# A change to a kernel

A Trainium2 kernel in raw Bass for eight cores. Each change is traced through the code before it is run; then its result is given, and at the end why.

## The inputs

From the reference program:

~~~python
D_MODEL = 4096
BATCH = 4
SEQ = 2048
DEPTH = 1
DEC_BATCH = 128
DEC_SEQ = 4
PAST_LEN = 16384
PAGE_SIZE = 128
N_MEM = 256
D_POOL = 3 * D_MODEL // 8
D_CONV = 3 * D_MODEL // 8
D_XATTN = D_MODEL - D_POOL - D_CONV
N_XHEADS = 4
XHEAD_DIM = D_XATTN // N_XHEADS
POOL_WINDOWS = (2, 4, 8, 16)
N_POOL_GROUPS = len(POOL_WINDOWS)
POOL_GROUP = D_POOL // N_POOL_GROUPS
POOL_STATE = max(POOL_WINDOWS) - 1
CONV_WIDTH = 31
CONV_STATE = CONV_WIDTH - 1
D_IN = 2 * D_POOL + 3 * D_CONV + 2 * D_XATTN
EPS = 1e-6
kernel_name = "pool_conv_memory_hybrid_step"
def setup_inputs(seed: int = 0) -> dict:
    key = jax.random.key(seed)
    ks = jax.random.split(key, 24)
    f32 = jnp.float32
    nrm = lambda k, shape, scale: jax.random.normal(k, shape, f32) * scale
    return {
        "x_prompt": nrm(ks[0], (BATCH, SEQ, D_MODEL), 1.0),
        "mem_prompt": nrm(ks[1], (BATCH, N_MEM, D_MODEL), 1.0),
        "x_sample": nrm(ks[2], (DEC_BATCH, DEC_SEQ, D_MODEL), 1.0),
        "cache_mem_k": nrm(ks[3], (DEPTH, DEC_BATCH, N_MEM, N_XHEADS, XHEAD_DIM), 1.0),
        "cache_mem_v": nrm(ks[4], (DEPTH, DEC_BATCH, N_MEM, N_XHEADS, XHEAD_DIM), 1.0),
        "state_pool": nrm(ks[5], (DEPTH, DEC_BATCH, POOL_STATE, D_POOL), 1.0),
        "state_conv": nrm(ks[6], (DEPTH, DEC_BATCH, CONV_STATE, D_CONV), 0.5),
        "norm_g": 1.0 + nrm(ks[7], (DEPTH, D_MODEL), 0.02),
        "mem_norm_g": 1.0 + nrm(ks[8], (DEPTH, D_MODEL), 0.02),
        "w_in": nrm(ks[9], (DEPTH, D_MODEL, D_IN), D_MODEL ** -0.5),
        "w_mem_k": nrm(ks[10], (DEPTH, D_MODEL, D_XATTN), D_MODEL ** -0.5),
        "w_mem_v": nrm(ks[11], (DEPTH, D_MODEL, D_XATTN), D_MODEL ** -0.5),
        "w_pool": nrm(ks[12], (DEPTH, N_POOL_GROUPS, POOL_GROUP, POOL_GROUP), POOL_GROUP ** -0.5),
        "pool_scale": 1.0 + nrm(ks[13], (DEPTH, D_POOL), 0.02),
        "w_dw": nrm(ks[14], (DEPTH, CONV_WIDTH, D_CONV), CONV_WIDTH ** -0.5),
        "b_dw": nrm(ks[15], (DEPTH, D_CONV), 0.01),
        "conv_ln_g": 1.0 + nrm(ks[16], (DEPTH, D_CONV), 0.02),
        "conv_ln_b": nrm(ks[17], (DEPTH, D_CONV), 0.01),
        "w_pw": nrm(ks[18], (DEPTH, D_CONV, D_CONV), D_CONV ** -0.5),
        "w_out": nrm(ks[19], (DEPTH, D_MODEL, D_MODEL), D_MODEL ** -0.5),
        "final_norm_g": 1.0 + nrm(ks[20], (D_MODEL,), 0.02),
    }
~~~

## The kernel

This version passes the check below. Parts that the changes do not touch are left out, as marked.

~~~python
import contextlib
import collections
import numpy as np
import concourse.bass as bass
import concourse.mybir as mybir
from concourse.bass_utils import run_bass_kernel_spmd
F32 = mybir.dt.float32
BF16 = mybir.dt.bfloat16
AF = mybir.ActivationFunctionType
ALU = mybir.AluOpType
AX = mybir.AxisListType
NCORES = 8
D = 4096
NPR = 1024
NH = 32
NS = 64
NT = NPR + NH + NS
W = NPR + NS
EPS = 1e-6
POOLW = (2, 4, 8, 16)
C_G, C_MG, C_PSC, C_BDW, C_LNG, C_LNB, C_WDW, C_INV, C_END = 0, 32, 64, 76, 88, 100, 112, 484, 548
# ... lines 22 to 38 left out
    ("u", 9, (8,), 291), ("gg", 10, (), 294), ("vv", 10, (), 304), ("u", 10, (), 309), ("u", 11, (), 313), ("ga", 9, (), 316),
    ("ga", 10, (9,), 325), ("gg", 11, (10,), 334), ("vv", 11, (), 343), ("ga", 11, (), 348), ("mix", 11, (), 348),
    ("q", 0, (), 356), ("q", 1, (), 366), ("q", 2, (), 376), ("q", 3, (), 384), ("q", 4, (), 384), ("st", 0, (), 384),
    ("q", 5, (), 384), ("q", 6, (), 384), ("q", 7, (), 384),
)
SCORES = [("s", j // 3) if j % 3 == 1 else ("p", j - (j + 1) // 3) for j in range(12)]
# ... lines 45 to 51 stand in the diff
FINISH = {PLACE[7, t] + (1 if t < 7 else 0): t for t in range(8)}
FINISH[PLACE[7, 9]] = 8
FT = (0, 1, 2, 3, 4, 5, 6)
WO_AT = (10, 11, 12, 0, 1, 2, 3, 4, 5, 6, 7, 8, 9, 10, 0, 1, 2, 3, 4, 5, 6, 8, 9, 10, 7, 0, 1, 2, 3, 4, 5, 6)
WO_ORDER = tuple(range(20)) + (20, 21, 24, 22, 23, 25, 26, 27, 28, 29, 30, 31)
# ... lines 57 to 60 left out
        self.sem, self.known, self.by = sem, known, by
        self.n, self.found = 0, {}
    def up(self, *name):
        assert not name or name not in self.found or self.by > 1, name
        self.n += self.by
        self.found[name] = self.n
        return self.by
    def at(self, *name):
        return self.by if self.known is None else self.known[name]
def build_program(known=None):
    nc = bass.Bass("TRN2", target_bir_lowering=False)
    def din(name, shape):
        return nc.dram_tensor(name, list(shape), F32, kind="ExternalInput").ap()
    def dout(name, shape):
        return nc.dram_tensor(name, list(shape), F32, kind="ExternalOutput").ap()
# ... lines 76 to 91 left out
    y_d = dout("y", [W, D])
# ... lines 93 to 98 left out
    with contextlib.ExitStack() as st:
        ntile = [0]
        def at(name, off, shape, dt):
            ntile[0] += 1
            size = int(np.prod(shape)) * (4 if dt is F32 else 2)
            assert off % 32 == 0 and BASE + off + size <= TOP, (name, off, size, TOP - BASE)
            return nc.alloc_sbuf_tensor_at("%s_%d" % (name, ntile[0]), [128] + list(shape), dt, offset=BASE + off)
        HT = at("HT", 0, [32, NT], BF16)
        HTS = 32 * NT * 2
# ... lines 108 to 110 left out
        IDB = at("IDB", o + 2208, [128], BF16)
        NST = at("NST", o + 2720, [36], F32)
        R = o + 2880
        R_SS = R + 26112
# ... lines 115 to 117 left out
        R_EA = R + 99200
# ... lines 119 to 126 left out
        EU = at("EU", R_AT, [EUW], F32)
        TW = [at("TW", R_AT + 5440 * (1 + i), [EUW], F32) for i in range(2)]
        SGt = at("SGt", R_AT + 10880, [W], F32)
        PL = [at("PL", R_AT + 16320 + 2176 * i, [W], BF16) for i in range(3)]
        WP = at("WP", R_AT + 22848, [3, 384], BF16)
# ... lines 132 to 136 left out
        HM = at("HM", R_YB + 21760, [32, 256], BF16)
        KST = [at("KST", R_END, [256], F32), at("KST", R_YB + 38144, [256], F32)]
        XT = [at("XT", R, [D], F32), at("XT", R + 16384, [D], F32), at("XT", R_AT + 512, [D], F32)]
        XN = [at("XN", R_YB + 4352, [D], BF16), at("XN", R_YB + 13056, [D], BF16)]
# ... lines 141 to 143 left out
        QC = at("QC", R + 78336, [1, W], BF16)
        Q = [QA[:, c, :] for c in range(5)] + [QB[:, 0, :], QB[:, 1, :], QC[:, 0, :]]
        MU = at("MU", R_EA, [W], F32)
        RS = at("RS", R_EA + 4352, [W], F32)
        ONF = at("ONF", R_END, [128], F32)
        LNX = [at("LNX", R_SS + 2176 * LN_ORDER.index(j), [W], BF16) for j in range(12)]
        CCB = [at("CCB", R + 52224 + 2176 * j, [W], BF16) for j in range(12)]
        c_off = [R + 80512] + [R_Q + 2176 * c for c in range(5)] + [R_HI, R_LO]
        CCC = [at("CCC", c_off[c], [W], BF16) for c in range(8)]
        SGB = at("SGB", R + 82688, [W], F32)
        KT = at("KT", R_EA, [8, 256], BF16)
        PB = at("PB", R_EA + 4096, [4, 256], BF16)
# ... lines 156 to 158 left out
        VB = at("VB", R_SS, [2, 1024], BF16)
        SGC = [at("SGC", R_SS + 4096 + 4352 * i, [W], F32) for i in range(2)]
        w_off = [8192 * i for i in range(8)] + [R_SS + 8192 * i for i in range(3)] + [HTS, HTS + 8192]
        WO = [at("wo", off, [8, 512], BF16) for off in w_off]
        XY = [at("XY", off, [512], F32) for off in [R_EA + 2048 * i for i in range(4)] + [R + 82688, R + 84736, 65536, 67584]]
        JK = at("JK", 65536 + 4096, [512], BF16)
        SSQ = at("SSQ", 65536 + 5120, [9, 8], F32)
        SP2 = at("SP2", 65536 + 5568, [8], F32)
        R2 = at("R2", 65536 + 5440, [32], F32)
        MH = at("MH", R + 112256, [128], F32)
        YF = [at("YF", R_SS + 4096 * i, [1024], F32) for i in range(6)]
        FG = at("FG", HTS, [D], F32)
        YC = [at("YC", HTS + 16384 + 4096 * i, [1024], F32) for i in range(2)]
        YQ = [at("YQ", off, [512], F32) for off in (R + 78336, R - 2880)]
        CC = CCA + CCB + CCC
        PZ = [st.enter_context(nc.psum_tensor("pz%d" % i, [128, 1024], F32)) for i in range(3)]
        PS = [st.enter_context(nc.psum_tensor("ps%d" % i, [128, 512], F32)) for i in range(2)]
        PZ16 = [t.bitcast(BF16) for t in PZ]
        PS16 = [t.bitcast(BF16) for t in PS]
        PO = [PZ[i // 2][:, (i % 2) * 512:(i % 2) * 512 + 512] for i in range(6)] + [PS[i][:, :] for i in range(2)]
        TB = [(PZ16[b // 2][:, (b % 2) * 1024:(b % 2) * 1024 + 1024] if b < 6 else PS16[b - 6][:, 0:1024])
              .rearrange("p (k n) -> p k n", k=8) for b in range(8)]
        counts = {}
        def count(name, by):
            counts[name] = Count(st.enter_context(nc.semaphore(name)), None if known is None else known[name], by)
            return counts[name]
        pe, act, dve = count("pe_done", 1), count("act_done", 1), count("dve_done", 1)
        consts_in, ident_in = [count("consts_in%d" % i, 16) for i in range(2)], count("ident_in", 16)
        x_in = [count("x_in%d" % i, 16) for i in range(3)]
        w_loaded = [count("w_in%d" % i, 16) for i in range(NSLOT)]
        wp_in, kt_in, vb_in, fg_in = (count(n, 16) for n in ("wp_in", "kt_in", "vb_in", "fg_in"))
        esa_in, eus_in = count("esa_in", 16), count("eus_in", 16)
        css_out, pss_out, psp_out = count("css_out", 16), count("pss_out", 16), count("psp_out", 16)
        csp_out = [count("csp_out%d" % i, 16) for i in range(2)]
        kst_out = [count("kst_out%d" % i, 16) for i in range(2)]
        y_parked = [count("y_parked%d" % i, 16) for i in range(3)]
        y_back = [count("y_back%d" % i, 16) for i in range(3)]
        wo_in = [count("wo_in%d" % i, 16) for i in range(13)]
        xr_in = [count("xr_in%d" % i, 16) for i in range(8)]
# ... lines 198 to 204 stand in the diff
        last_z, last_s = [None] * 3, [None] * 2
        jobs = []
        def hold(job, z=None, s=None):
            jobs.append(job)
            if z is not None:
# ... lines 210 to 250 left out
        after = {}
        def note(what):
            after.setdefault(len(LOADS) - 1 + NSLOT, []).append(what)
        for kind, i, mixes, _ in MAIN:
            if kind == "k":
                LOADS += [("mk", 2 * i + h) for h in range(2)]
            elif kind == "v":
                LOADS += [("mv", 4 * i + h) for h in range(4)]
            elif kind in FIRST:
# ... lines 260 to 276 left out
        holder = dict(enumerate(po_before))
        queue = collections.deque(sorted(range(8), key=lambda i: jobs.index(po_before[i])))
        bank, bank_before = [], []
        for n, bt in enumerate(ORDER):
            bank.append(queue.popleft())
            bank_before.append(holder[bank[n]])
            holder[bank[n]] = n
            if bt not in HELD:
                queue.append(bank[n])
        def home(n):
            b, t = ORDER[n]
            if (b, t) in HELD:
                return PO[bank[n]]
            if (b, t) not in KEPT:
                return XY[n % 8][:]
            return YC[b // 2][:, 512 * (b % 2):512 * (b % 2) + 512] if b < 4 else YQ[b - 4][:]
        def col(c):
            return CS[:, c:c + 1]
        TILES = [(x_d[128 * i:min(NT, 128 * i + 128), :], min(NT - 128 * i, 128)) for i in range(9)]
        TILES += [(mem_d[0:128, :], 128), (mem_d[128:256, :], 128)]
        SEGS = ((0, 512), (512, 1024), (1024, W))
# ... lines 298 to 303 stand in the diff
                n = LOAD[what]
                tensor.wait_ge(w_loaded[n % NSLOT].sem, w_loaded[n % NSLOT].at(n))
                return slots[n % NSLOT][0:128, 0:k * (2048 // k if k != 12 else 128)].rearrange("p (k n) -> p k n", k=k)
            def z_free(job):
                b = z_before[job]
# ... lines 309 to 316 left out
            def transposes(i, half, banks):
                rows = TILES[i][1]
# ... lines 319 to 323 left out
                for q, b in zip(qs, banks):
                    if 0 < i < 9:
                        tensor.wait_ge(dve.sem, dve.at("ht", i - 1, q))
                    elif i >= 9 and half == 1:
                        tensor.wait_ge(dve.sem, dve.at("ht", i, q + 2))
                    for k in range(8):
                        kc = q * 8 + k
                        ins = tensor.transpose(out=TB[b][:, k, 0:rows], in_=XN[i % 2][0:rows, kc * 128:(kc + 1) * 128],
                                               identity=IDB[0:rows, 0:rows])
                    ins.then_inc(pe.sem, pe.up("tr", i, q))
            def piece(kind, u, p, half):
                view = slot_view(("in", 2 * FIRST[kind] + half), 16)
                tensor.wait_ge(dve.sem, dve.at("ht", 2 * p + 1, 1))
                for k in range(16):
                    kc = half * 16 + k
                    ins = tensor.matmul(PZ[u][:, p * 256:p * 256 + 256], lhsT=view[:, k, :], rhs=HT[:, kc, p * 256:p * 256 + 256],
                                        start=kc == 0, stop=kc == 31)
                return ins
            def unit(kind, i, middle=None):
# ... lines 343 to 345 left out
                for half in range(2):
                    what = ("in", 2 * (FIRST[kind] + i) + half)
                    view = slot_view(what, 16)
                    for k in range(16):
# ... lines 350 to 356 left out
                        for sg, c in todo:
                            if sg < 2:
                                ins = tensor.matmul(PZ[z][:, sg * 512:sg * 512 + 512], lhsT=view[:, c % 16, :],
                                                    rhs=HT[:, c, sg * 512:sg * 512 + 512], start=c == 0, stop=c == 31)
                            else:
                                ins = tensor.matmul(PS[s][:, 0:NT - lo], lhsT=view[:, c % 16, :], rhs=HT[:, c, lo:NT],
                                                    start=c == 0, stop=c == 31)
                    ins.then_inc(pe.sem, pe.up("used", LOAD[what]))
            def mix(j):
# ... lines 366 to 371 left out
                for cc in range(3):
                    for sg, (a, b) in enumerate(SEGS):
                        out = PZ[z][:, a:b] if sg < 2 else PS[s][:, 0:NS]
                        ins = tensor.matmul(out, lhsT=WP[:, cc, dj * 128:(dj + 1) * 128], rhs=PL[cc][:, a:b], start=cc == 0, stop=cc == 2)
                ins.then_inc(pe.sem, pe.up("mix", j))
            def k_unit(c):
                z = zs["k", c]
                z_free(("k", c))
                for half in range(2):
                    view = slot_view(("mk", 2 * c + half), 16)
                    for k in range(16):
                        kc = half * 16 + k
                        ins = tensor.matmul(PZ[z][:, 0:256], lhsT=view[:, k, :], rhs=HM[:, kc, :], start=kc == 0, stop=kc == 31)
                    ins.then_inc(pe.sem, pe.up("used", LOAD["mk", 2 * c + half]))
            def v_unit(v):
                z = zs["v", v]
                z_free(("v", v))
                for q in range(4):
                    view = slot_view(("mv", 4 * v + q), 8)
                    for k in range(8):
                        kc = q * 8 + k
                        for m in range(2):
                            ins = tensor.matmul(PZ[z][:, m * 512:m * 512 + 256], lhsT=HM[:, kc, m * 128:(m + 1) * 128],
                                                rhs=view[:, k, :], start=kc == 0, stop=kc == 31)
                    ins.then_inc(pe.sem, pe.up("used", LOAD["mv", 4 * v + q]))
            def stats():
                tensor.wait_ge(dve.sem, dve.at("ones"))
                for n, src in enumerate((SS, QS)):
# ... lines 400 to 402 left out
                    for sg, (a, b) in enumerate(SEGS):
                        out = PZ[z][:, a:b] if sg < 2 else PS[s][:, 0:NS]
                        ins = tensor.matmul(out, lhsT=ONF[:], rhs=src[:, a:b], start=True, stop=True)
                    ins.then_inc(pe.sem, pe.up("st", n))
            def probs_transposed(j):
# ... lines 408 to 411 left out
                for h in range(4):
                    for mc in range(2):
                        ins = tensor.transpose(out=tv[:, 2 * h + mc, :], in_=PB[:, h, mc * 128:(mc + 1) * 128], identity=IDB[:])
                ins.then_inc(pe.sem, pe.up("tr2", j))
            def scores(j):
# ... lines 417 to 420 left out
                if kind == "p":
# ... lines 422 to 424 left out
                    for h in range(4):
                        for ec in range(2):
                            c = 2 * h + ec
                            ins = tensor.matmul(PZ[z][:, h * 256:(h + 1) * 256], lhsT=Q[c][:, i * 128:(i + 1) * 128], rhs=KT[:, c, :],
# ... lines 429 to 432 left out
                for h in range(4):
                    for ec in range(2):
                        c = 2 * h + ec
                        for jj in range(4):
                            s_ = 4 * i + jj
                            w0 = NPR + (4 * s_ if s_ < 8 else 4 * s_ - 28)
                            ins = tensor.matmul(PZ[z][32 * jj:32 * jj + 32, h * 256:(h + 1) * 256], lhsT=Q[c][:, w0:w0 + 32],
# ... lines 440 to 444 left out
            def pv_sample(q, h):
# ... lines 446 to 449 left out
                for jj in range(2 * h, 2 * h + 2):
                    s_ = 4 * q + jj
                    view = slot_view(("cv", s_), 2)
                    for c in range(8):
                        for mc in range(2):
                            o_ = c * 16 + 4 * jj - 8 * h
                            ins = tensor.matmul(PZ[z][:, o_:o_ + 4], lhsT=view[:, mc, c * 128:(c + 1) * 128],
                                                rhs=PTS[:, 2 * (c // 2) + mc, 4 * s_:4 * s_ + 4], start=mc == 0, stop=mc == 1)
                    ins.then_inc(pe.sem, pe.up("used", LOAD["cv", s_]))
            def pv_prompt(c):
# ... lines 460 to 462 left out
                for mc in range(2):
                    for sg in range(2):
                        ins = tensor.matmul(PZ[z][:, sg * 512:(sg + 1) * 512], lhsT=VB[:, mc, c * 128:(c + 1) * 128],
# ... lines 466 to 477 left out
            for u, kind in enumerate(("gg", "vv")):
                for half in range(2):
                    what = ("in", 2 * FIRST[kind] + half)
                    view = slot_view(what, 16)
                    for k in range(16):
                        kc = half * 16 + k
                        ins = tensor.matmul(PS[u][:, 0:NT - NPR], lhsT=view[:, k, :], rhs=HT[:, kc, NPR:NT], start=kc == 0, stop=kc == 31)
# ... lines 485 to 513 left out
            for j in range(12):
# ... lines 515 to 523 left out
                for kc in range(12):
                    for sg, (a, b) in enumerate(SEGS):
                        out = PZ[z][:, a:b] if sg < 2 else PS[s][:, 0:NS]
                        ins = tensor.matmul(out, lhsT=view[:, kc, :], rhs=LNX[kc][:, a:b], start=kc == 0, stop=kc == 11)
                ins.then_inc(pe.sem, pe.up("used", LOAD["pw", j]))
# ... lines 529 to 542 left out
            def quarters(n, b, t, qs):
                to = OT[t][0]
                for q in qs:
# ... lines 546 to 549 left out
                    for k in range(8):
                        kc = 8 * q + k
                        ins = tensor.matmul(PO[bank[n]], lhsT=CC[kc][:, to:to + 128], rhs=WO[WO_AT[k_]][:, k, :],
                                            start=kc == 0, stop=kc == 31)
                    if t == 7 and b < 6 and b % 2:
                        ins.then_inc(pe.sem, pe.up("wo", k_))
                    elif q == 3:
                        ins.then_inc(pe.sem, pe.up("y", n))
                if t == 7 and b < 6 and b % 2:
                    pe.found["y", n] = pe.n
            def bank_free(n):
                before = bank_before[n]
                if isinstance(before, int):
                    tensor.wait_ge(dve.sem, dve.at("yt", before))
# ... lines 564 to 566 left out
            for n, (b, t) in enumerate(ORDER):
                if n != 1:
                    bank_free(n)
                if t == 9:
                    for q in range(4):
# ... lines 572 to 574 left out
                        for k in range(8):
                            kc = 8 * q + k
                            for h in range(2):
                                ins = tensor.matmul(PO[bank[n]][64 * h:64 * h + 64, :], lhsT=CC[kc][:, NPR:W],
                                                    rhs=WO[WO_AT[4 * (b - 1 + h) + q]][:, k, :], start=kc == 0, stop=kc == 31)
                        ins.then_inc(pe.sem, pe.up("wo", 4 * (b - 1) + q))
                    pe.found["y", n] = pe.n
                elif n == 0:
                    quarters(0, 0, 0, (0, 1, 2))
                    bank_free(1)
                    quarters(1, 0, 1, (0, 1, 2))
                    quarters(0, 0, 0, (3,))
                elif n == 1:
# ... lines 588 to 595 stand in the diff
                rows, xt, xn = TILES[i][1], XT[i % 3], XN[i % 2]
                scalar.wait_ge(x_in[i % 3].sem, x_in[i % 3].at(i))
                if i >= 2:
                    scalar.wait_ge(pe.sem, pe.at("tr", i - 2, 1))
                scalar.activation(out=xn[0:rows, :], in_=xt[0:rows, :], func=AF.Square,
                                  accum_out=NST[0:rows, i:i + 1]).then_inc(act.sem, act.up("xsq", i))
                scalar.wait_ge(act.sem, act.n)
                scalar.activation(out=NST[0:rows, 12 + i:13 + i], in_=NST[0:rows, i:i + 1], func=AF.Sqrt, scale=1.0 / D,
                                  bias=EPS).then_inc(act.sem, act.up("rms", i))
                scalar.wait_ge(dve.sem, dve.at("rstd", i))
                scalar.activation(out=xn[0:rows, 0:2048], in_=xt[0:rows, 0:2048], func=AF.Copy,
                                  scale=NST[0:rows, 24 + i:25 + i]).then_inc(act.sem, act.up("xn", i))
# ... lines 608 to 637 left out
            def take_ga(j):
# ... lines 639 to 641 left out
                scalar.activation(out=SGt[:, NPR:W], in_=PS[s][:, 0:NS], func=AF.Silu).then_inc(act.sem, act.up("s", ("ga", j)))
# ... lines 643 to 680 left out
            def take_probs(j):
# ... lines 682 to 693 left out
                for k in range(8):
                    ins = scalar.copy(out=dv[:, k], in_=sv[:, k])
# ... lines 696 to 709 left out
            for kind, i, _, steps in MAIN:
# ... lines 711 to 725 left out
                elif kind == "q":
                    if i == 5:
                        scalar.wait_ge(dve.sem, dve.at("var"))
                        scalar.activation(out=RS[:], in_=RS[:], func=AF.Sqrt, scale=1.0, bias=EPS).then_inc(act.sem, act.up("std"))
# ... lines 730 to 738 left out
            for j in range(12):
# ... lines 740 to 743 left out
                scalar.activation(out=SGB[:, NPR:W], in_=PS[s][:, 0:NS], func=AF.Silu).then_inc(act.sem, act.up("s", ("gb", j)))
# ... lines 745 to 750 left out
            for c in range(8):
# ... lines 752 to 755 left out
                scalar.activation(out=SGC[b][:, NPR:W], in_=PS[s][:, 0:NS], func=AF.Silu).then_inc(act.sem, act.up("s", ("gc", c)))
# ... lines 757 to 760 left out
            def finish(n):
# ... lines 762 to 764 left out
                if t < 8:
                    scalar.wait_ge(dve.sem, dve.at("sum", t))
                    squares = R2[:, t:t + 1]
                else:
                    scalar.wait_ge(pe.sem, pe.at("halves"))
                    squares = PO[queue[0]][:, 0:1]
                scalar.activation(out=R2[:, 10 + t:11 + t], in_=squares, func=AF.Sqrt, scale=1.0 / D, bias=EPS).then_inc(
                    act.sem, act.up("rms2", t))
                rs = R2[:, 20 + t:21 + t]
                if t == 7:
                    scalar.wait_ge(dve.sem, dve.at("rstd2", t))
                    for i, (y, c0) in enumerate(((YQ[0][:], 2048), (YQ[1][:], 2560), (home(PLACE[6, 7]), 3072))):
                        scalar.activation(out=y, in_=y, func=AF.Copy, scale=rs).then_inc(act.sem, act.up())
                        scalar.wait_ge(act.sem, act.n)
                        scalar.dma_start(out=y_d[896:1024, c0:c0 + 512], in_=y).then_inc(last_out[i].sem, last_out[i].up(0))
# ... lines 780 to 793 stand in the diff
                if n:
                    scalar.wait_ge(act.sem, act.at("ysq", n - 1))
                if t == 9:
                    c = b // 2
                    scalar.activation(out=JK[:], in_=yt, func=AF.Square, accum_out=SP2[:, c:c + 1]).then_inc(act.sem, act.up("ysq", n))
                    finish(n)
                    continue
                scalar.activation(out=JK[:], in_=yt, func=AF.Square, accum_out=SSQ[:, t, b:b + 1]).then_inc(act.sem, act.up("ysq", n))
                finish(n)
        def vector_program():
            vector = nc.vector
            def take_transposed(i, half, banks):
                rows = TILES[i][1]
                dst, gcol, c0 = (HT, C_G, 128 * i) if i < 9 else (HM, C_MG, (i - 9) * 128)
                for q, b in zip(TH[half][0], banks):
                    vector.wait_ge(pe.sem, pe.at("tr", i, q))
                    vector.tensor_tensor(
                        out=dst[:, q * 8:(q + 1) * 8, c0:c0 + rows], in0=TB[b][:, :, 0:rows],
                        in1=CS[:, gcol + q * 8:gcol + q * 8 + 8][:, :, None].broadcast_to([128, 8, rows]), op=ALU.mult).then_inc(
                        dve.sem, dve.up("ht", i, q))
            def norm(i):
                rows = TILES[i][1]
                vector.wait_ge(act.sem, act.at("rms", i))
                vector.reciprocal(out=NST[0:rows, 24 + i:25 + i], in_=NST[0:rows, 12 + i:13 + i]).then_inc(dve.sem, dve.up("rstd", i))
                vector.wait_ge(dve.sem, dve.n)
                vector.tensor_scalar(out=XN[i % 2][0:rows, 2048:4096], in0=XT[i % 3][0:rows, 2048:4096], scalar1=NST[0:rows, 24 + i:25 + i],
                                     scalar2=None, op0=ALU.mult).then_inc(dve.sem, dve.up("xn", i))
            def unit_done(kind, i):
                vector.wait_ge(pe.sem, pe.at("used", LOAD["in", 2 * (FIRST[kind] + i) + 1]))
            def take_vv(j):
# ... lines 824 to 826 left out
                vector.tensor_tensor(out=EA[b][:, 0:NH], in0=PS[s][:, 0:NH], in1=EA[b][:, 0:NH], op=ALU.mult).then_inc(dve.sem, dve.up())
                vector.wait_ge(esa_in.sem, esa_in.at(j))
                vector.tensor_tensor(out=ESA[:, :, 30:34], in0=PS[s][:, NH:NH + NS].rearrange("p (s r) -> p s r", s=16),
                                     in1=SGS[b][:].rearrange("p (s r) -> p s r", s=16), op=ALU.mult).then_inc(dve.sem, dve.up("s", ("vv", j)))
                vector.tensor_tensor(out=EA[b][:, NH:], in0=PZ[z][:, :], in1=EA[b][:, NH:], op=ALU.mult).then_inc(
# ... lines 832 to 834 left out
                ys = YB[j][:, NPR:W].rearrange("p (s r) -> p s r", s=16)
# ... lines 836 to 840 left out
                for t_ in range(4):
                    vector.wait_ge(dve.sem, dve.at("s", ("vv", j)) if t_ == 0 else dve.n)
                    vector.tensor_tensor(out=tmp, in0=ESA[:, :, t_:t_ + 31], in1=CS[:, wc:wc + 31][:, None, :].broadcast_to([128, 16, 31]),
                                         op=ALU.mult).then_inc(dve.sem, dve.up("esa", j) if t_ == 3 else dve.up())
                    vector.wait_ge(dve.sem, dve.n)
                    vector.tensor_reduce(out=ys[:, :, t_:t_ + 1], in_=tmp, axis=AX.X, op=ALU.add).then_inc(dve.sem, dve.up())
                vector.wait_ge(dve.sem, dve.n)
                vector.tensor_scalar(out=ys, in0=ys, scalar1=col(C_BDW + j), scalar2=None, op0=ALU.add).then_inc(dve.sem, dve.up("ys", j))
            def conv(j, k):
                b = j % 2
                wc = C_WDW + j * 31
                if k < TAPS:
                    for h in range(2):
                        o_ = YB[j][:, h * 512:(h + 1) * 512]
                        i_ = EA[b][:, 2 + k + h * 512:2 + k + h * 512 + 512]
                        if k == 0:
                            vector.wait_ge(dve.sem, dve.at("z", ("vv", j)))
                            vector.tensor_scalar(out=o_, in0=i_, scalar1=col(wc), scalar2=col(C_BDW + j), op0=ALU.mult, op1=ALU.add).then_inc(
# ... lines 859 to 877 left out
            def take_u(j):
# ... lines 879 to 884 left out
                src = EU
                for l in range(1, g + 2):
# ... lines 887 to 892 left out
                    src = TW[l % 2]
# ... lines 894 to 975 left out
            for kind, i, mixes, steps in MAIN:
# ... lines 977 to 987 left out
                elif kind == "u":
                    take_u(i)
                elif kind == "mix":
                    take_mix(i)
                elif kind == "st":
# ... lines 993 to 995 left out
                elif kind == "q" and i == 5:
# ... lines 997 to 1001 left out
                elif kind == "q" and i == 6:
                    for j in LN_ORDER[2:]:
                        layer_norm(j)
            for j in range(12):
# ... lines 1006 to 1008 left out
                vector.tensor_tensor(out=CCB[j][:, NPR:W], in0=PS[s][:, 0:NS], in1=SGB[:, NPR:W], op=ALU.mult).then_inc(
                    dve.sem, dve.up("s", ("pw", j)))
                vector.tensor_tensor(out=CCB[j][:, 0:NPR], in0=PZ[z][:, :], in1=SGB[:, 0:NPR], op=ALU.mult).then_inc(
# ... lines 1012 to 1014 left out
            for c in range(8):
# ... lines 1016 to 1019 left out
                vector.tensor_tensor(out=CCC[c][:, NPR:W], in0=OS[:, c, :], in1=SGC[b][:, NPR:W], op=ALU.mult).then_inc(dve.sem, dve.up())
                vector.wait_ge(pe.sem, pe.at("pv", c))
                vector.tensor_tensor(out=CCC[c][:, 0:NPR], in0=PZ[z][:, :], in1=SGC[b][:, 0:NPR], op=ALU.mult).then_inc(
                    dve.sem, dve.up("z", ("pv", c)))
            def root(t):
                vector.wait_ge(act.sem, act.at("rms2", t))
# ... lines 1026 to 1059 stand in the diff
                vector.wait_ge(pe.sem, pe.at("y", n))
                vector.wait_ge(xr_in[n % 8].sem, xr_in[n % 8].at(n))
                vector.tensor_tensor(out=home(n), in0=PO[bank[n]], in1=XY[n % 8][:], op=ALU.add).then_inc(dve.sem, dve.up("yt", n))
                if (b, t) == (6, 0):
                    vector.wait_ge(fg_in.sem, fg_in.at(0))
# ... lines 1065 to 1071 stand in the diff
                            vector.tensor_tensor(out=y, in0=y, in1=FG[64 * h:64 * h + 64, c0:c0 + 512], op=ALU.mult).then_inc(
# ... lines 1073 to 1079 stand in the diff
                if n in FINISH:
                    if FINISH[n] == 8:
                        finish_samples()
                    else:
                        finish_tile(FINISH[n])
        def gpsimd_program():
# ... lines 1086 to 1099 left out
            for k in range(4, len(LOADS)):
# ... lines 1101 to 1103 left out
                for what, i in after.get(k, ()):
# ... lines 1105 to 1107 left out
                    elif what == "kt":
# ... lines 1109 to 1112 left out
                    elif what == "vb":
# ... lines 1114 to 1117 left out
            for k in WO_ORDER:
                if k in (1, 2):
                    gpsimd.wait_ge(pe.sem, pe.at("used", LOAD["in", 2 * (FIRST["gc"] + 4 + k) + 1]))
                elif k in (3, 7):
                    gpsimd.wait_ge(pe.sem, pe.at("used", LOAD["in", 2 * (FIRST["gc"] + 7) + (k == 7)]))
                elif k == 11:
                    gpsimd.wait_ge(dve.sem, dve.at("z", ("pv", 7)))
                elif k > 12:
# ... lines 1126 to 1135 stand in the diff
                    gpsimd.wait_ge(yt_out[n % 8].sem, yt_out[n % 8].at(n))
                gpsimd.dma_start(out=YF[m % 6][:], in_=y_d[128 * t:128 * t + 128, p * 1024:(p + 1) * 1024]).then_inc(
                    yf_in[m % 6].sem, yf_in[m % 6].up(m))
        def sync_program():
            sync = nc.sync
            def x_load(i):
                src, rows = TILES[i]
# ... lines 1143 to 1145 left out
                sync.dma_start(out=XT[i % 3][0:rows, :], in_=src).then_inc(x_in[i % 3].sem, x_in[i % 3].up(i))
# ... lines 1147 to 1174 left out
            def xr_load(n):
                if n >= len(ORDER):
                    return
                b, t = ORDER[n]
                xr, sem = XY[n % 8], xr_in[n % 8]
                if n >= 8:
                    sync.wait_ge(act.sem, act.at("ysq", n - 8))
                    if ORDER[n - 8] not in KEPT + HELD:
# ... lines 1183 to 1189 left out
            def yf_store(m):
                t, p = FT[m // 3], m % 3
                sync.wait_ge(dve.sem, dve.at("yf", m))
                sync.dma_start(out=y_d[128 * t:128 * t + 128, p * 1024:(p + 1) * 1024], in_=YF[m % 6][:]).then_inc(
                    yf_out[m % 6].sem, yf_out[m % 6].up(m))
            def yt_store(n, c0):
                t = ORDER[n][1]
                sync.dma_start(out=y_d[128 * t:128 * t + 128, c0:c0 + 512], in_=XY[n % 8][:]).then_inc(yt_out[n % 8].sem, yt_out[n % 8].up(n))
# ... lines 1198 to 1211 left out
            for kind, i, _, steps in MAIN:
                for j, k in conv_steps(done, steps):
                    if k == TAPS and j < 3:
                        sync.wait_ge(dve.sem, dve.at("conv", j, TAPS - 1))
                        sync.dma_start(out=y_d[128 * j:128 * j + 128, 0:W], in_=YB[j][:]).then_inc(y_parked[j].sem, y_parked[j].up(j))
# ... lines 1217 to 1219 left out
                elif kind == "u":
                    stores_u(i)
                elif kind == "k":
                    sync.wait_ge(act.sem, act.at("z", ("k", i)))
                    sync.dma_start(out=mk_d[i], in_=KST[i % 2][:]).then_inc(kst_out[i % 2].sem, kst_out[i % 2].up(i))
                elif kind == "v":
# ... lines 1226 to 1229 left out
                elif kind == "mix":
                    sync.wait_ge(dve.sem, dve.at("z", ("mix", 11)))
                    for j in range(3):
                        sync.wait_ge(y_parked[j].sem, y_parked[j].at(j))
                        sync.dma_start(out=YF3[j][:], in_=y_d[128 * j:128 * j + 128, 0:W]).then_inc(y_back[j].sem, y_back[j].up(j))
# ... lines 1235 to 1238 left out
            for n, (b, t) in enumerate(ORDER):
                if n == PLACE[1, 0]:
                    sync.wait_ge(pe.sem, pe.at("wo", 2))
                    sync.dma_start(out=FG[:], in_=fg_d).then_inc(fg_in.sem, fg_in.up(0))
                xr_load(n + 3)
                if b < 6 and t < 7:
                    sync.wait_ge(dve.sem, dve.at("yt", n))
                    yt_store(n, 512 * b)
                if n not in FINISH:
# ... lines 1248 to 1273 stand in the diff
        gpsimd_program()
        sync_program()
        for c in counts.values():
            for engine in (nc.tensor, nc.scalar, nc.vector, nc.gpsimd, nc.sync):
                engine.wait_ge(c.sem, c.n)
    return nc, {name: c.found for name, c in counts.items()}
def _host_inputs(inp):
# ... lines 1281 to 1290 left out
    def tiled(w, kk, n):
        k, c = w.shape
# ... lines 1293 to 1332 left out
def kernel(**inputs):
# ... lines 1334 to 1339 left out
    R = res.results
# ... lines 1341 to 1363 left out
~~~

## The check

Each version is built for the chip and then run in the instruction-level simulator with its race detector on. The run must end, and the outputs must be finite and agree with the reference within bounds. A version can fail by a data race, a semaphore race, a deadlock, NaN or inf, wrong values, a read of memory that it has not written, or a refusal by the build. The simulator fills memory that was never written with NaN and refuses most reads of bytes that still belong to an earlier tile. The race detector takes semaphore waits and drains, with what follows from them, as order. Queue order serves between TensorE's matmuls and transposes, except in the row-tile case below; on another engine it does not order a compute instruction's write after an earlier compute instruction's read, whatever the distance. It also counts as data races, when nothing orders them, two engines on one PSUM bank and 32-partition quadrant, reads included; two matmuls from different row tiles of one tiling mode into one bank and quadrant; and two Pool instructions in which different Q7 cores both read or both write the same 16 partitions, the cores being counted from each operand's start partition. A wait on an engine's compute instruction covers its earlier compute instructions. Most reads of SBUF or PSUM bytes last written under another tensor's name are refused, padding included.

## Change 1, to the kernel above

~~~diff
--- before.py
+++ after.py
@@ -45,7 +45,7 @@
 ACT_READS = ("gg", "u", "ga", "k", "v", "q", "gb", "gc", "tr", "pvs")
 PIECES = {3: ((0, 0),), 4: ((1, 0),), 5: ((0, 1),), 6: ((1, 1),), 7: ((0, 2), (1, 2)), 8: ((0, 3), (1, 3))}
 ORDER = [(b, t) for b in range(6) for t in (((9,) if b % 2 else ()) + tuple(range(8)))]
-ORDER += [(6, 0), (6, 1), (7, 0), (7, 1), (6, 2), (7, 2)] + [(b, t) for t in range(3, 8) for b in (6, 7)] + [(7, 9)]
+ORDER += [(b, t) for t in range(8) for b in (6, 7)] + [(7, 9)]
 PLACE = {bt: n for n, bt in enumerate(ORDER)}
 KEPT = tuple((b, 7) for b in range(6))
 HELD = ((1, 9), (3, 9), (5, 9))
@@ -198,7 +198,7 @@
         yt_out = [count("yt_out%d" % i, 16) for i in range(8)]
         yf_in = [count("yf_in%d" % i, 16) for i in range(6)]
         yf_out = [count("yf_out%d" % i, 16) for i in range(6)]
-        last_out = [count("last_out%d" % i, 16) for i in range(5)]
+        last_out = [count("last_out%d" % i, 16) for i in range(4)]
         kept_out = count("kept_out", 16)
         zs, ss = {}, {}
         z_before, s_before = {}, {}
@@ -298,6 +298,10 @@
         LO = {"gg": NPR, "vv": NPR, "u": NPR + 16, "ga": NPR + NH, "q": NPR + NH, "gb": NPR + NH, "gc": NPR + NH}
         OT = [(128 * i, 128 * i, 128) for i in range(8)] + [(NPR, NPR + NH, NS)]
         TH = (((2, 3), (4, 5)), ((0, 1), (6, 7)))
+        def pair_store(engine, sem, c, src):
+            for h in range(2):
+                c0 = 1024 * c + 512 * h
+                engine.dma_start(out=y_d[NPR:W, c0:c0 + 512], in_=src[64 * h:64 * h + 64, :]).then_inc(sem.sem, sem.up("pair", c, h))
         def tensor_program():
             tensor = nc.tensor
             def slot_view(what, k):
@@ -588,8 +592,12 @@
                     quarters(1, 0, 1, (3,))
                 else:
                     quarters(n, b, t, (0, 1, 2, 3))
-            tensor.wait_ge(dve.sem, dve.at("sum", 8))
-            tensor.matmul(PO[queue[0]][:, 0:1], lhsT=MH[:], rhs=SP2[:, 4:5], start=True, stop=True).then_inc(pe.sem, pe.up("halves"))
+            tensor.wait_ge(dve.sem, dve.at("mh"))
+            tensor.wait_ge(dve.sem, dve.at("yt", holder[queue[0]]))
+            for c in range(4):
+                tensor.wait_ge(act.sem, act.at("ysq", PLACE[2 * c + 1, 9]))
+                ins = tensor.matmul(PO[queue[0]][:, 0:1], lhsT=MH[:], rhs=SP2[:, c:c + 1], start=c == 0, stop=c == 3)
+            ins.then_inc(pe.sem, pe.up("halves"))
         def scalar_program():
             scalar = nc.scalar
             def norm(i):
@@ -780,14 +788,11 @@
                 elif t == 8:
                     scalar.wait_ge(dve.sem, dve.at("rstd2", t))
                     for i in range(2):
-                        f = YF[3 + i]
                         scalar.wait_ge(yf_out[3 + i].sem, yf_out[3 + i].at(15 + i))
-                        scalar.activation(out=f[:, 0:512], in_=home(PLACE[HELD[i]]), func=AF.Copy, scale=rs).then_inc(act.sem, act.up())
-                        scalar.wait_ge(act.sem, act.n)
-                        for h in range(2):
-                            c0 = 1024 * i + 512 * h
-                            scalar.dma_start(out=y_d[NPR:W, c0:c0 + 512], in_=f[64 * h:64 * h + 64, 0:512]).then_inc(
-                                last_out[3 + i].sem, last_out[3 + i].up(0))
+                        scalar.activation(out=YF[3 + i][:, 0:512], in_=home(PLACE[HELD[i]]), func=AF.Copy, scale=rs).then_inc(
+                            act.sem, act.up("pair", i))
+                    scalar.wait_ge(act.sem, act.at("pair", 1))
+                    pair_store(scalar, last_out[3], 1, YF[4][:, 0:512])
             for n, (b, t) in enumerate(ORDER):
                 yt = home(n)
                 scalar.wait_ge(dve.sem, dve.at("yt", n))
@@ -1026,34 +1031,44 @@
                 vector.reciprocal(out=R2[:, 20 + t:21 + t], in_=R2[:, 10 + t:11 + t]).then_inc(dve.sem, dve.up("rstd2", t))
                 vector.wait_ge(dve.sem, dve.n)
                 return R2[:, 20 + t:21 + t]
-            def scaled(y, rs, c0, a, b, name):
-                vector.scalar_tensor_tensor(out=y[a:b, :], in0=y[a:b, :], scalar=rs[a:b, :], in1=FG[a:b, c0:c0 + y.shape[1]],
+            def scaled(y, rs, c0, name):
+                vector.scalar_tensor_tensor(out=y[:, :], in0=y[:, :], scalar=rs, in1=FG[:, c0:c0 + y.shape[1]],
                                             op0=ALU.mult, op1=ALU.mult).then_inc(dve.sem, dve.up(*name))
             def finish_tile(t):
+                if t == 7:
+                    pieces(6, (0,))
                 vector.wait_ge(act.sem, act.at("ysq", PLACE[7, t]))
                 vector.tensor_reduce(out=R2[:, t:t + 1], in_=SSQ[:, t, :], axis=AX.X, op=ALU.add).then_inc(dve.sem, dve.up("sum", t))
+                if t == 7:
+                    pieces(6, (1,))
                 rs = root(t)
                 if t == 7:
                     for p in range(2):
                         vector.tensor_scalar(out=YC[p][:], in0=YC[p][:], scalar1=rs, scalar2=None, op0=ALU.mult).then_inc(
                             dve.sem, dve.up("yc", p))
                 else:
-                    scaled(home(PLACE[6, t]), rs, 3072, 0, 128, ("y6", t))
-                scaled(home(PLACE[7, t]), rs, 3584, 0, 128, ("y7", t))
-                if t < 7:
-                    pieces(t, rs)
-            def pieces(t, rs):
-                for p in range(3):
+                    scaled(home(PLACE[6, t]), rs, 3072, ("y6", t))
+                scaled(home(PLACE[7, t]), rs, 3584, ("y7", t))
+                if t == 7:
+                    pieces(6, (2,))
+                if t < 6:
+                    pieces(t, (0, 1, 2))
+            def pieces(t, ps):
+                rs = R2[:, 20 + t:21 + t]
+                for p in ps:
                     m = 3 * FT.index(t) + p
                     vector.wait_ge(yf_in[m % 6].sem, yf_in[m % 6].at(m))
-                    scaled(YF[m % 6], rs, 1024 * p, 0, 128, ("yf", m))
+                    scaled(YF[m % 6], rs, 1024 * p, ("yf", m))
             def finish_samples():
-                vector.wait_ge(act.sem, act.at("ysq", PLACE[7, 9]))
-                vector.tensor_reduce(out=SP2[:, 4:5], in_=SP2[:, 0:4], axis=AX.X, op=ALU.add).then_inc(dve.sem, dve.up("sum", 8))
+                y = YF[5][:, 512:1024]
+                vector.wait_ge(yf_out[5].sem, yf_out[5].at(17))
+                vector.wait_ge(dve.sem, dve.at("yt", PLACE[7, 9]))
+                for h in range(2):
+                    rows = slice(64 * h, 64 * h + 64)
+                    vector.tensor_tensor(out=y[rows, :], in0=home(PLACE[7, 9])[rows, :], in1=FG[rows, 3072 + 512 * h:3584 + 512 * h],
+                                         op=ALU.mult).then_inc(dve.sem, dve.up())
                 rs = root(8)
-                for h in range(2):
-                    scaled(home(PLACE[7, 9]), rs, 3072 + 512 * h, 64 * h, 64 * h + 64, ("pair", 3, h))
-                vector.wait_ge(yf_out[5].sem, yf_out[5].at(17))
+                vector.tensor_scalar(out=y, in0=y, scalar1=rs, scalar2=None, op0=ALU.mult).then_inc(dve.sem, dve.up("pair", 3))
                 vector.tensor_scalar(out=YF[5][:, 0:512], in0=home(PLACE[5, 9]), scalar1=rs, scalar2=None, op0=ALU.mult).then_inc(
                     dve.sem, dve.up("pair", 2))
             for n, (b, t) in enumerate(ORDER):
@@ -1065,7 +1080,7 @@
                     vector.wait_ge(act.sem, act.at("ysq", PLACE[5, 7]))
                     for y, c0, c1 in ((YC[0], 0, 1024), (YC[1], 1024, 2048), (YQ[0], 2048, 2560), (YQ[1], 2560, 3072)):
                         vector.tensor_tensor(out=y[:], in0=y[:], in1=FG[:, c0:c1], op=ALU.mult).then_inc(dve.sem, dve.up("kept", c0))
-                elif (b, t) == (6, 1):
+                elif (b, t) == (7, 0):
                     for i, bt in enumerate(HELD):
                         for h in range(2):
                             y, c0 = home(PLACE[bt])[64 * h:64 * h + 64, :], 1024 * i + 512 * h
@@ -1073,7 +1088,7 @@
                                 dve.sem, dve.up("held", i, h))
                     for h in range(2):
                         vector.tensor_tensor(out=MH[:, 64 * h:64 * h + 64], in0=IDB[:, 0:64], in1=IDB[:, 64:128], op=ALU.add).then_inc(
-                            dve.sem, dve.up())
+                            dve.sem, dve.up(*(("mh",) if h else ())))
                 elif (b, t) == (6, 7):
                     vector.wait_ge(act.sem, act.at("ysq", n))
                     vector.tensor_tensor(out=home(n), in0=home(n), in1=FG[:, 3072:3584], op=ALU.mult).then_inc(dve.sem, dve.up("y6", 7))
@@ -1126,10 +1141,11 @@
                     gpsimd.wait_ge(pe.sem, pe.at("wo", max(x for x in range(k) if WO_AT[x] == WO_AT[k])))
                 gpsimd.dma_start(out=WO[WO_AT[k]][:].rearrange("p k n -> p (k n)"), in_=w_out_d[k]).then_inc(
                     wo_in[WO_AT[k]].sem, wo_in[WO_AT[k]].up(k))
-            gpsimd.wait_ge(pe.sem, pe.at("wo", 23))
             for m in range(21):
                 t, p = FT[m // 3], m % 3
-                if m >= 6:
+                if m < 6:
+                    gpsimd.wait_ge(pe.sem, pe.at("wo", 21 + m // 2))
+                else:
                     gpsimd.wait_ge(yf_out[m % 6].sem, yf_out[m % 6].at(m - 6))
                 for b in (2 * p, 2 * p + 1):
                     n = PLACE[b, t]
@@ -1248,26 +1264,29 @@
                     continue
                 t = FINISH[n]
                 if t == 8:
-                    for h in range(2):
-                        sync.wait_ge(dve.sem, dve.at("pair", 3, h))
-                        sync.dma_start(out=y_d[NPR:W, 3072 + 512 * h:3584 + 512 * h], in_=XY[n % 8][64 * h:64 * h + 64, :]).then_inc(
-                            kept_out.sem, kept_out.up(2 + h))
+                    sync.wait_ge(dve.sem, dve.at("pair", 3))
+                    pair_store(sync, kept_out, 3, YF[5][:, 512:1024])
+                    sync.wait_ge(act.sem, act.at("pair", 0))
+                    pair_store(sync, kept_out, 0, YF[3][:, 0:512])
                     sync.wait_ge(dve.sem, dve.at("pair", 2))
-                    for h in range(2):
-                        sync.dma_start(out=y_d[NPR:W, 2048 + 512 * h:2560 + 512 * h], in_=YF[5][64 * h:64 * h + 64, 0:512]).then_inc(
-                            kept_out.sem, kept_out.up(4 + h))
+                    pair_store(sync, kept_out, 2, YF[5][:, 0:512])
                     continue
                 if t < 7:
                     sync.wait_ge(dve.sem, dve.at("y6", t))
                     yt_store(PLACE[6, t], 3072)
                 else:
+                    yf_store(18)
+                    yf_store(19)
                     for p in range(2):
                         sync.wait_ge(dve.sem, dve.at("yc", p))
-                        sync.dma_start(out=y_d[896:1024, 1024 * p:1024 * p + 1024], in_=YC[p][:]).then_inc(kept_out.sem, kept_out.up(p))
+                        sync.dma_start(out=y_d[896:1024, 1024 * p:1024 * p + 1024], in_=YC[p][:]).then_inc(kept_out.sem, kept_out.up("yc", p))
                 sync.wait_ge(dve.sem, dve.at("y7", t))
                 yt_store(PLACE[7, t], 3584)
-                for p in range(3 if t < 7 else 0):
-                    yf_store(3 * FT.index(t) + p)
+                if t < 6:
+                    for p in range(3):
+                        yf_store(3 * FT.index(t) + p)
+                elif t == 7:
+                    yf_store(20)
         tensor_program()
         scalar_program()
         vector_program()
~~~

### Trace

1. Hunks in order.
- ORDER's tail becomes (6,t),(7,t) alternating, then (7,9). This moves PLACE, FINISH, PSUM bank rotation and XY slots.
- last_out shrinks to 4.
- pair_store is new: two 64-row stores per column pair c.
- TensorE's tail: one matmul on SP2[:,4:5] becomes four accumulating on SP2[:,0..3], with new waits.
- ScalarE's t==8 tail: YF[3], YF[4] halves; one pair is stored here, one by sync.
- VectorE: scaled loses row bounds; tile 6's pieces move into finish_tile(7); finish_samples writes YF[5][:,512:1024].
- HELD/MH work moves from (6,1) to (7,0), and "mh" is named.
- gpsimd: YF loads 0 to 5 wait on wo 21 + m//2.
- sync: stores follow the new order.

2. Order numbers. Blocks b=0..5 take 8+9+8+9+8+9 = 51 places. So PLACE[6,t] = 51+2t, PLACE[7,t] = 52+2t, PLACE[7,9] = 67. FINISH holds 53+2t for t<7 (53..65), 66 for t=7 and 67 for 8; no key collides. (7,0) is now 52, the place (6,1) had, so the HELD and MH work keeps its index. FG is still waited for at n=51.

3. Does an XY slot get reloaded before its store? (6,0) sits in XY[3]; its y6 store issues at sync n=53. The next user, n=59, loads at sync n=56 through `xr_load(n + 3)`, whose printed branch singles out entries not in KEPT + HELD; the lines inside it are left out. (7,t) is stored one iteration after its place, again before its reload. The last reload is 67 into XY[3], held by 59: stored at 61, loaded at 64. The sequence is at least as early as the reload everywhere.

4. Weight slots. k=24..27 use slots 7,0,1,2 and k=28..31 use 3,4,5,6, whose last earlier users are k=17..20. (7,0) now comes before (6,1), but those loads wait for at most wo 20, which (5,7) posts first. TensorE's wait lines in quarters are left out.

5. Is `gpsimd.wait_ge(pe.sem, pe.at("wo", 21 + m // 2))` too early? YF[0..5] lie at R_SS + 4096*i. WO slots 8,9,10 lie at R_SS + 8192*i. WO_AT[21]=8, WO_AT[22]=9, WO_AT[23]=10. m=0,1 overlay slot 8 and wait for 21; m=2,3 slot 9 and 22; m=4,5 slot 10 and 23. Those are the last readers, at (5,7). Each load writes all 1024 columns, so YF names every byte. The DRAM source is protected by the kept `yt_out` wait for both b, and the m>=6 loads keep yf_out.at(m-6).

6. Can the moved pieces deadlock? finish_tile(7) calls pieces(6,(0,)): m=18 needs the gpsimd load, which needs yf_out[0].at(12), stored by sync in t=4. m=19 and 20 need 13 and 14, also t=4. At n=66 sync waits for yf 18, yf 19, yc, y7, yf 20. VectorE produces 18, sum 7, 19, root, yc, y7, 20 without waiting on that sync iteration. ScalarE's finish(66) waits for sum 7, which needs ysq 66, issued before finish. At n=65 VectorE waits for ysq 65 and then posts sum 6, while ScalarE posts ysq 65 before waiting for sum 6. No cycle.

7. Scalar operand for tile 6: `rs = R2[:, 20 + t:21 + t]` is column 26, written by root(6) at n=65, followed there by `vector.wait_ge(dve.sem, dve.n)`. The Trainium skill's VectorE page says a same-engine read of a just-written scalar can be stale without a semaphore; that wait supplies it. Sum 7 writes column 7, other bytes.

8. The four matmuls. Three banks are held, five rotate, so after n=67 queue[0] was last held by n=63, an int. The removed sum-8 wait implied that VectorE had left that bank; now `dve.at("yt", holder[queue[0]])` does. Non-held outputs go to XY, so ScalarE does not read that bank. MH is covered by "mh", posted on the h=1 add and covering h=0. Each SP2[:,c] is covered by ysq of (2c+1,9), matching `c = b // 2`. Does accumulation work? start is set at c=0 only; the PSUM page states that this flag clears the bits and overwrites, and later matmuls add. No other TensorE group intervenes. The sum equals the old reduce-then-multiply.

9. finish_samples. YF[5] last carried m=17, since m=18..20 use YF[0..2]. `vector.wait_ge(yf_out[5].sem, yf_out[5].at(17))` now precedes the first write, and yt 67 is waited for before reading XY[3]. ysq 67 is no longer waited for there: the product goes to YF[5], so ScalarE and VectorE both only read XY[3]. root(8) waits for dve.n, covering both products before the in-place scale. in0 and FG share rows 0..63 or 64..127, so start partitions agree. Columns 3072+512h match the pair layout of (7,9).

10. ScalarE and sync stores. YF[3], YF[4] wait for yf_out at 15 and 16, then read HELD[0], HELD[1], each in its own bank; VectorE reads HELD[2]. rstd2 8 comes after the "held" multiplies on VectorE. Both activations finish before act pair 1; the scalar store reads YF[4], and sync waits for act pair 0 before YF[3]. Pair c=0,1,2,3 lands at 1024c+512h, each stored once. last_out indices used are 0..2 and 3, so four suffice. kept_out has no intermediate wait in the printed lines, only the final total, so concurrent increments are harmless there.

11. In-place scaling of y6 and y7 follows ysq PLACE[7,t], which covers the earlier ysq of (6,t) on ScalarE. YC's scaling in finish_tile(7) follows "kept" at n=51, with many dve.n waits between. The removed row slices in scaled covered 0..128 for tiles anyway, and the sample calls that used halves are gone.

12. Names: dve ("pair",2), ("pair",3) and act ("pair",0), ("pair",1) are each posted once, so the assertion for counts of one holds.

13. Weighing: no step left an open fault. The riskiest new accesses are the early YF loads over weight slots, closed by the slot-by-slot wo 21/22/23 waits, and the reused PSUM bank, closed by the yt wait on its holder. The forecast is that this version passes; the remaining doubt lies in left-out waits.

Verdict before the run: it passes the check (chance of passing: 87 in 100).

### Result

The version passed the check.

## Why change 1 passed

A near version failed with a data race:

~~~text
RaceCondition: Single-core race (core 0)
READ(XY_130_172) without proper synchronization with prior op WRITE(XY_130_172) which is DVE instruction #1347, but this READ is only synchronized with DVE instructions through #1342.
Prior Instruction I-16528 : DVE TensorTensor out=[dt.float32@XY_130_172_set:[[512, 128], [1, 512]]] in=[dt.float32@pz0_set+512:[[1024, 128], [1, 512]], dt.float32@XY_130_172_set:[[512, 128], [1, 512]]] op=AluOpType.add  update:S[dve_done]++1
[cut]
~~~

From that version to this one:

~~~diff
--- before.py
+++ after.py
@@ -1063,4 +1063,5 @@
                 y = YF[5][:, 512:1024]
                 vector.wait_ge(yf_out[5].sem, yf_out[5].at(17))
+                vector.wait_ge(dve.sem, dve.at("yt", PLACE[7, 9]))
                 for h in range(2):
                     rows = slice(64 * h, 64 * h + 64)
~~~

The risky place is the start of `finish_samples`, where VectorE multiplies `home(PLACE[7, 9])` by FG. That XY tile is VectorE's own output, written just before by the add that posts `dve.up("yt", n)` with n = 67. The earlier kernel waited there on `act.at("ysq", PLACE[7, 9])`. ScalarE posts that count only after waiting for yt 67, so it also ordered VectorE's read after its own write. The change removes that wait. `yf_out[5].at(17)` cannot replace it, since it stands for the store of an earlier piece.

The added `vector.wait_ge(dve.sem, dve.at("yt", PLACE[7, 9]))` closes the gap. The near version lacks exactly this line. Its message names a write by DVE #1347, a TensorTensor `add` from PSUM into XY_130_172, and a read synchronized only through #1342. The reader is not named; it is likely the first multiply of `finish_samples`.

The rule comes from the check's text, which takes semaphore waits and drains as order, and from the Trainium skill's VectorE page: the pipeline flush does not make a same-engine read after write safe. Behaviour on a chip: not run.

The trace in hindsight. The forecast was right. Step 9 decided it with "yt 67 is waited for before reading XY[3]", though it did not say that the removed ysq 67 wait had given that order, and step 13 ranked other accesses as riskiest.

Step 3 is false in "(7,t) is stored one iteration after its place": for t = 7 FINISH adds 0, so the store comes at n = 66, its own place. Step 8 is false in "Non-held outputs go to XY": `home` sends KEPT ones to YC or YQ; n = 63 does go to XY.

Steps 3 and 4 rested partly on left-out lines of `xr_load` and `quarters`. For the simulator, the pass settles step 13's doubt about left-out waits.

To carry over. When a wait on another engine's count is removed, check whether it also ordered the engine's read after its own earlier write; if so, another wait that covers that write, such as one on its own count, or an explicit drain must stand before the read.
